# A change to a kernel

A Trainium2 kernel in raw Bass. Each change is traced through the code before it is run; then its result is given, and at the end why.

## The inputs

From the reference program:

~~~python
D_MODEL = 2048
BATCH = 1
SEQ = 256
DEPTH = 1
SB_HEADS = 8
SB_HEAD_DIM = 128
SB_WIDTH = SB_HEADS * SB_HEAD_DIM
MLA_HEADS = 8
MLA_NOPE_DIM = 128
MLA_ROPE_DIM = 64
MLA_V_DIM = 128
MLA_Q_RANK = 512
MLA_KV_RANK = 256
MLA_WIDTH = MLA_HEADS * MLA_V_DIM
MLA_QK_DIM = MLA_NOPE_DIM + MLA_ROPE_DIM
MIX_WIDTH = SB_WIDTH + MLA_WIDTH
ROPE_THETA = 10000.0
Q_BLOCK = 128
IN_PROJ_WIDTH = 3 * SB_WIDTH + MLA_Q_RANK + MLA_KV_RANK + MLA_ROPE_DIM
IN_SPLITS = [SB_WIDTH, 2 * SB_WIDTH, 3 * SB_WIDTH, 3 * SB_WIDTH + MLA_Q_RANK,
             3 * SB_WIDTH + MLA_Q_RANK + MLA_KV_RANK]
PEER_HEADS = 8
PEER_N_KEYS = 128
PEER_N_EXPERTS = PEER_N_KEYS * PEER_N_KEYS
PEER_QUERY_DIM = 256
PEER_HALF = PEER_QUERY_DIM // 2
PEER_TOPK = 16
PEER_CHUNK = 128
NORM_EPS = 1e-6
kernel_name = "hymba_sba_mla_peer_adaln_block"
_drawn_inputs = setup_inputs
def setup_inputs(seed: int = 0) -> dict:
    key = jax.random.key(seed)
    ks = jax.random.split(key, 24)
    f32 = jnp.float32
    D = D_MODEL
    def nrm(k, shape, scale):
        return jax.random.normal(k, shape, f32) * scale
    def gain(k, shape):
        return 1.0 + 0.02 * jax.random.normal(k, shape, f32)
    offset = jax.random.randint(ks[2], (BATCH, 1), 0, 1024, dtype=jnp.int32)
    positions = (offset + jnp.arange(SEQ, dtype=jnp.int32)[None, :]).astype(jnp.int32)
    return {
        "x": nrm(ks[0], (BATCH, SEQ, D), 1.0),
        "c": nrm(ks[1], (BATCH, D), 1.0),
        "positions": positions,
        "w_ada": nrm(ks[3], (DEPTH, D, 6 * D), D ** -0.5),
        "b_ada": nrm(ks[4], (DEPTH, 6 * D), 0.02),
        "norm1_g": gain(ks[5], (DEPTH, D)),
        "w_in": nrm(ks[6], (DEPTH, D, IN_PROJ_WIDTH), D ** -0.5),
        "mla_q_norm_g": gain(ks[7], (DEPTH, MLA_Q_RANK)),
        "w_uq": nrm(ks[8], (DEPTH, MLA_Q_RANK, MLA_HEADS * MLA_QK_DIM), MLA_Q_RANK ** -0.5),
        "mla_kv_norm_g": gain(ks[9], (DEPTH, MLA_KV_RANK)),
        "w_ukv": nrm(ks[10], (DEPTH, MLA_KV_RANK, MLA_HEADS * (MLA_NOPE_DIM + MLA_V_DIM)), MLA_KV_RANK ** -0.5),
        "out_norm_sba_g": gain(ks[11], (DEPTH, SB_WIDTH)),
        "out_norm_mla_g": gain(ks[12], (DEPTH, MLA_WIDTH)),
        "w_o": nrm(ks[13], (DEPTH, MIX_WIDTH, D), MIX_WIDTH ** -0.5),
        "norm2_g": gain(ks[14], (DEPTH, D)),
        "w_peer_q": nrm(ks[15], (DEPTH, D, PEER_HEADS * PEER_QUERY_DIM), D ** -0.5),
        "peer_keys1": nrm(ks[16], (DEPTH, PEER_HEADS, PEER_N_KEYS, PEER_HALF), PEER_HALF ** -0.5),
        "peer_keys2": nrm(ks[17], (DEPTH, PEER_HEADS, PEER_N_KEYS, PEER_HALF), PEER_HALF ** -0.5),
        "peer_u": nrm(ks[18], (DEPTH, PEER_N_EXPERTS, D), D ** -0.5),
        "peer_v": nrm(ks[19], (DEPTH, PEER_N_EXPERTS, D), PEER_HEADS ** -0.5),
        "final_norm_g": gain(ks[20], (D,)),
    }
def setup_inputs(seed=0):
    import zlib
    import numpy as np
    out = dict(_drawn_inputs(seed))
    spreads = {}
    factors = {'norm1_g': 3.943,
     'mla_q_norm_g': 8.0,
     'mla_kv_norm_g': 4.349,
     'out_norm_sba_g': 14.246,
     'out_norm_mla_g': 14.623,
     'norm2_g': 10.403,
     'final_norm_g': 8.47}
    for name, (base, spread) in spreads.items():
        noise = np.random.default_rng([zlib.crc32(name.encode()), seed]).standard_normal(out[name].shape)
        drawn = base * np.exp(spread * noise) if base else spread * noise
        out[name] = __import__('jax').numpy.asarray(drawn.astype(out[name].dtype))
    for name, factor in factors.items():
        out[name] = (out[name] * factor).astype(out[name].dtype)
    return out
~~~

## The kernel

This version passes the check below. Parts that the changes do not touch are left out, as marked.

~~~python
import math
from contextlib import ExitStack
import numpy as np
import concourse.bass as bass
from concourse import mybir
ALU = mybir.AluOpType
ACT = mybir.ActivationFunctionType
AX = mybir.AxisListType
F32 = mybir.dt.float32
F32R = mybir.dt.float32r
I32 = mybir.dt.int32
U32 = mybir.dt.uint32
P = 128
D = 2048
KC = D // P
T = 256
TT = T // P
H = 8
QR, KVR, ROPE, HALF = 512, 256, 64, 32
NK = 128
# ... lines 21 to 27 left out
KB = 1024
def build(nc, x, c, positions, w_ada, b_ada, norm1_g, w_in, mla_q_norm_g, w_uq, mla_kv_norm_g,
# ... lines 30 to 32 left out
    nc_sem = lambda name: ctx.enter_context(nc.semaphore(name))
    BASE = 16512
    A, B, C, E = BASE, BASE + 128 * KB, BASE + 172 * KB, BASE + 196 * KB
    def at(name, offset, shape, dtype=F32):
        return nc.alloc_sbuf_tensor_at(name, shape, dtype, offset=offset)
# ... lines 38 to 43 left out
    ring = [at(f"ring{s}", A + 32 * KB * s, [P, 32 * KB // 4]) for s in range(3)]
    xs = at("xs", A + 96 * KB, [P, TT, D])
    sbq = at("sbq", A + 96 * KB, [P, H, T])
    sbk = at("sbk", A + 104 * KB, [P, H, T])
    x2 = at("x2", A + 96 * KB, [P, TT, D])
    s_all = at("s_all", A + 96 * KB, [P, TT, 2 * H, NK])
    hT = at("hT", A + 112 * KB, [P, KC, T])
    mix = at("mix", A + 112 * KB, [P, 2 * H, T])
    h2T = at("h2T", A + 112 * KB, [P, KC, T])
    qnT = at("qnT", B, [P, H, T])
    knT = at("knT", B + 8 * KB, [P, H, T])
    vm = at("vm", B + 16 * KB, [P, TT, H * P])
    sbv = at("sbv", B + 24 * KB, [P, TT, H * P])
    qpeT = at("qpeT", B + 32 * KB, [P, H // 2, T])
    kpeT = at("kpeT", B + 36 * KB, [P, 2, T])
    tri = at("tri", B + 38 * KB, [P, P])
    mask_sb = at("mask_sb", B + 38 * KB + 512, [P, P])
    mask_mla = at("mask_mla", B + 39 * KB, [P, 3 * P])
    trig = at("trig", B + 40 * KB + 512, [P, 8, TT * HALF])
    lat = at("lat", C, [P, TT, QR + KVR + ROPE])
    cqT = at("cqT", C + 7 * KB, [P, QR // P, T])
    ckvT = at("ckvT", C + 11 * KB, [P, KVR // P, T])
    qpe = at("qpe", C + 13 * KB, [P, TT, H * ROPE])
    kpad = at("kpad", C + 17 * KB, [P, 2, TT, P])
    vrow = at("vrow", C, [P, 2, P])
    junk = at("junk", B, [P, D])
    acc = at("acc", C + 20 * KB, [P, 2, 512])
    za = [at(f"za{k}", C + 4608 * k, [P, 3, 384]) for k in range(2)]
    ma = [at(f"ma{k}", C + 9216 + 3072 * k, [P, 2, 384]) for k in range(2)]
# ... lines 73 to 79 stand in the diff
    acc4 = at("acc4", B + 40 * KB, [P, 2, 512])
    h2s = at("h2s", B, [P, KC, 2, T], F32R)
    kT = at("kT", B + 32 * KB, [P, 2 * H, P])
    pq = at("pq", B + 40 * KB, [P, 2, 2, T])
    hid = at("hid", A, [P, NTILES, T])
    uT = [at(f"uT{g}", B + 32 * KB + 2 * KB * g, [P, 512]) for g in range(4)]
    ulo = [at(f"ulo{g}", B + 32 * KB + 2 * KB * g, [P, 512], F32R) for g in range(4)]
    ubuf = [at(f"ubuf{s}", C + 8 * KB * s, [P, D]) for s in range(3)]
    wk = at("wk", A + 112 * KB, [P, 2, 2, NK])
    cand = at("cand", A + 114 * KB, [P, 2, TOPK * TOPK])
    oh = at("oh", A + 116 * KB, [P, 2 * TOPK, TOPK])
    tk_v = at("tk_v", A + 118 * KB, [P, 3, TOPK])
    tk_i = at("tk_i", A + 118 * KB + 192, [P, 3, TOPK], U32)
    tk_ab = at("tk_ab", A + 118 * KB + 384, [P, 2, TOPK], U32)
    tk_f = at("tk_f", A + 118 * KB + 512, [P, 4, TOPK])
    best = at("best", A + 119 * KB, [P, TT * H, TOPK])
    selT = at("selT", B + 32 * KB, [P, 3, T])
    oneh1 = at("oneh1", B, [P, 2, 4, NK])
    oneh2 = at("oneh2", B + 4 * KB, [P, 2, 4, NK])
    negT = at("negT", B + 8 * KB, [P, T])
    slot = at("slot", B + 9 * KB, [P, 2, 3])
# ... lines 101 to 106 stand in the diff
    yo = at("yo", A + 32 * KB, [P, TT, D])
    junk3 = at("junk3", A + 48 * KB, [P, 2, 512])
    ident = small("ident", [P, P])
    ones = small("ones", [P, P])
    iota = small("iota", [P, P])
# ... lines 112 to 115 left out
    cact = small("cact", [P, KC])
    a1c = small("a1c", [P, KC])
    a2q = small("a2q", [P, KC])
    sh2q = small("sh2q", [P, KC])
# ... lines 120 to 125 left out
    rt = at("rt", e_next[0], [P, 2, H * HALF])
    uhi = [at(f"uhi{g}", B + 40 * KB + 2 * KB * g, [P, 512], F32R) for g in range(2)]
# ... lines 128 to 131 left out
    x2_dram = nc.dram_tensor("x2_scratch", (P, TT * D), F32, kind="Internal").ap()
    g2_dram = nc.dram_tensor("g2_scratch", (1, D), F32, kind="Internal").ap()
    filled = [nc_sem(f"bank{b}_filled") for b in range(8)]
    emptied = [nc_sem(f"bank{b}_emptied") for b in range(8)]
    unit, used = {}, [0] * 8
    def plan(names, banks):
        for k, name in enumerate(names):
            b = banks[k % len(banks)]
            unit[name] = (b, used[b])
            used[b] += 1
# ... lines 142 to 148 left out
    def full(eng, name):
        b, o = unit[name]
        eng.wait_ge(filled[b], o + 1)
        return ps[:, b, :]
    def empty(ins, name):
        ins.then_inc(emptied[unit[name][0]], 1)
    def copied(eng, name):
        b, o = unit[name]
        eng.wait_ge(emptied[b], o + 1)
    class Steps:
        def __init__(self, name):
            self.sem, self.n = nc_sem(name), 0
        def add(self, ins):
            ins.then_inc(self.sem, 1)
            self.n += 1
            return self.n
        def wait(self, eng, n=None):
            eng.wait_ge(self.sem, self.n if n is None else n)
    vec_steps, act_steps, pool_steps = Steps("vector_steps"), Steps("scalar_steps"), Steps("gpsimd_steps")
    ada_view = w_ada[0].rearrange("(kc p) n -> p kc n", p=P)
    ring_loaded = [nc_sem(f"ring{s}_loaded") for s in range(3)]
    ring_loads = [[], [], []]
    ring_read = [[], [], []]
    item = {}
    ada_summed = nc_sem("ada_summed")
    ada_columns = nc_sem("ada_columns")
    def plan_load(name, slot, read_by, pieces=1):
        item[name] = (slot, len(ring_loads[slot]))
        ring_loads[slot].append((ring_loads[slot] or [0])[-1] + pieces)
        ring_read[slot].append(read_by)
    def load(eng, name, *pieces):
        slot, n = item[name]
        if n:
            eng.wait_ge(*ring_read[slot][n - 1])
        for dst, src in pieces:
            eng.dma_start(dst, src).then_inc(ring_loaded[slot], 16)
    def loaded(eng, name):
        slot, n = item[name]
        eng.wait_ge(ring_loaded[slot], 16 * ring_loads[slot][n])
        return ring[slot]
    def unit_read(name):
        return (filled[unit[name][0]], unit[name][1] + 1)
    KH = KC // 2
    HALVED = 8
    ada_part_loaded = [nc_sem(f"ada_part{a}_loaded") for a in range(2)]
    ada_half_summed = nc_sem("ada_half_summed")
    def ada_load(eng, k):
        slot = item[f"ada{k}"][0]
        load(eng, f"ada{k}", (ring[slot][:, :].rearrange("p (kc n) -> p kc n", kc=KC),
                              ada_view[:, :, 512 * k:512 * k + 512]))
    def ada_load_parts(eng, k, first=False):
        for a in range(2):
            if not first:
                eng.wait_ge(*((ada_half_summed, k - HALVED), (ada_summed, k))[a])
            eng.dma_start(ring[2][:, 4096 * a:4096 * a + 4096].rearrange("p (kc n) -> p kc n", kc=KH),
                          ada_view[:, KH * a:KH * a + KH, 512 * k:512 * k + 512]).then_inc(ada_part_loaded[a], 16)
    def ada_sum(k, acc=acc):
        dve = nc.vector
        a = acc[:, k % 2, :]
        if k < HALVED:
            w = loaded(dve, f"ada{k}")[:, :].rearrange("p (kc n) -> p kc n", kc=KC)
        else:
            w = ring[2][:, :].rearrange("p (kc n) -> p kc n", kc=KC)
        if k >= 2:
            dve.wait_ge(ada_columns, k - 1)
        for kc in range(KC):
            if k >= HALVED and kc % KH == 0:
                dve.wait_ge(ada_part_loaded[kc // KH], 16 * (k - HALVED + 1))
            if kc == 0:
                ins = nc.vector.tensor_scalar(a, w[:, 0, :], cact[:, 0:1], None, ALU.mult)
            else:
                ins = nc.vector.scalar_tensor_tensor(out=a, in0=w[:, kc, :], scalar=cact[:, kc:kc + 1],
                                                     in1=a, op0=ALU.mult, op1=ALU.add)
            if k >= HALVED and kc == KH - 1:
                ins.then_inc(ada_half_summed, 1)
                dve.wait_ge(ada_half_summed, k - HALVED + 1)
            elif kc < KC - 1:
                vec_steps.add(ins)
                vec_steps.wait(dve)
        ins.then_inc(ada_summed, 1)
    def ada_cols(k, acc=acc):
        pe = nc.tensor
        pe.wait_ge(ada_summed, k + 1)
# ... lines 232 to 234 left out
        ins.then_inc(ada_columns, 1)
    ada_bias = nc_sem("ada_bias_added")
    def ada_finish(part, count):
        nc.vector.wait_ge(ada_columns, 4 * (part + count))
        lo, hi = KC * part, KC * (part + count)
# ... lines 240 to 251 stand in the diff
    inv_freq = (np.float32(10000.0) ** (-np.arange(0, ROPE, 2, dtype=np.float32) / np.float32(ROPE))).astype(np.float32)
    with nc.Block() as block:
        @block.sync
        def _(sp):
            for k, vecs in enumerate((VA, VB)):
                for v, r, n in vecs:
                    sp.dma_start(vrow[r:r + n, k, :], v[0].rearrange("(r q) -> r q", q=P)).then_inc(vec_loaded, 16)
# ... lines 259 to 264 stand in the diff
                pool.dma_start(posi[:, :], positions[0].rearrange("(t p) -> p t", p=P)).then_inc(pos_loaded, 16)
            st_ = pool_steps
            st_.add(nc.gpsimd.memset(ident[:, :], 0.0))
            st_.add(nc.gpsimd.memset(ones[:, :], 1.0))
            st_.add(nc.gpsimd.memset(tri[:, :], 1.0))
# ... lines 270 to 285 left out
            st_.add(nc.gpsimd.iota(iota[:, :], [[1, P]], base=0, channel_multiplier=0,
                                   allow_small_or_imprecise_dtypes=True))
            st_.add(nc.gpsimd.iota(iota16[:, :], [[1, TOPK]], base=0, channel_multiplier=0,
# ... lines 289 to 300 left out
        def _(act):
            copied(act, "vecB")
            nc.scalar.activation(cact[:, :], vcB[:, 0:KC], ACT.Exp, scale=-1.0).then_inc(silu_exp, 1)
# ... lines 304 to 316 left out
        def _(dve):
            full(dve, "vecA")
            empty(nc.vector.tensor_copy(vcA[:, :], ps[:, unit["vecA"][0], 0:P]), "vecA")
            full(dve, "vecB")
            empty(nc.vector.tensor_copy(vcB[:, :], ps[:, unit["vecB"][0], 0:38]), "vecB")
            dve.wait_ge(silu_exp, 1)
            vec_steps.add(nc.vector.tensor_scalar_add(cact[:, :], cact[:, :], 1.0))
            vec_steps.wait(dve)
            vec_steps.add(nc.vector.reciprocal(cact[:, :], cact[:, :]))
            vec_steps.wait(dve)
            vec_steps.add(nc.vector.tensor_tensor(cact[:, :], cact[:, :], vcB[:, 0:KC], ALU.mult))
            vec_steps.wait(dve)
            for k in range(8):
                ada_sum(k)
                if k == 2:
                    dve.wait_ge(row_var, 1)
                    nc.vector.tensor_scalar(st[:, 2:4], st[:, 0:2], 1.0 / D, EPS, ALU.mult, ALU.add).then_inc(row_var, 1)
                    dve.wait_ge(row_std, 1)
                    nc.vector.reciprocal(st[:, 2:4], st[:, 2:4]).then_inc(row_rstd, 1)
            ada_finish(0, 2)
# ... lines 337 to 378 stand in the diff
    def group(eng, name, width, kc):
        return loaded(eng, name)[:, 0:kc * width].rearrange("p (kc n) -> p kc n", kc=kc)
    def contract(pe, name, half, lhs, rhs, kc):
        for k in range(kc):
            ins = nc.tensor.matmul(half, lhs(k), rhs(k), start=(k == 0), stop=(k == kc - 1))
        return ins
# ... lines 385 to 391 stand in the diff
        @block.gpsimd
        def _(pool):
            for k in range(8, 16):
                ada_load_parts(pool, k, first=(k == 8))
        @block.tensor
        def _(pe):
            for u in range(8):
                bank = take(pe, f"hT{u}")
# ... lines 400 to 403 left out
                fill(ins, f"hT{u}")
            for u in range(8):
                copied(pe, f"hT{u}")
            ada_next = [8]
            for name, _, width in IN_ITEMS:
                w = group(pe, name, width, KC)
                for i in range(2):
                    bank = take(pe, f"{name}_{i}")
                    if name[0] in "cv":
                        ins = contract(pe, name, bank[:, 0:width], lambda k: hT[:, k, P * i:P * i + P],
                                       lambda k: w[:, k, :], KC)
                    else:
                        for b in range(2):
                            ins = contract(pe, name, bank[:, T * b:T * b + T],
                                           lambda k: w[:, k, P * (2 * i + b):P * (2 * i + b) + P],
                                           lambda k: hT[:, k, :], KC)
                    fill(ins, f"{name}_{i}")
                if name != "cq":
# ... lines 422 to 544 left out
        def _(dve):
            v = vec_steps
            def step(ins):
                v.add(ins)
                v.wait(dve)
# ... lines 550 to 585 left out
            nc.vector.tensor_scalar(lm[:, 1, :], lm[:, 1, :], 1.0 / KVR, EPS, ALU.mult, ALU.add).then_inc(lat_var, 1)
# ... lines 587 to 596 left out
            k0 = QR + KVR
# ... lines 598 to 601 left out
            nc.vector.tensor_copy(kpad[:, 1, :, ROPE:P], kpad[:, 0, :, 0:ROPE]).then_inc(kpad_ready, 1)
            for k in range(10, 16):
                ada_sum(k)
            for t in range(TT):
# ... lines 606 to 617 left out
                nc.vector.tensor_tensor(q[:, :, HALF:ROPE], r1, r2, ALU.add).then_inc(qpe_ready, 1)
# ... lines 619 to 621 left out
    neg_abs, log_term, decay_ready, log_weight, weight_exp, weights_ready = map(
        nc_sem, ("neg_abs", "log_term", "decay_ready", "log_weight", "weight_exp", "weights_ready"))
    row_max, row_exp, probs_ready, squares_ready, squares_summed, x2_loaded = map(
        nc_sem, ("row_max", "row_exp", "probs_ready", "squares_ready", "squares_summed", "x2_loaded"))
# ... lines 626 to 631 left out
    with nc.Block() as block:
# ... lines 633 to 732 left out
        def _(dve):
            v = vec_steps
            def step(ins):
                v.add(ins)
                v.wait(dve)
            def begin(j):
                h, k = j // 2, (j // 2) % 2
                if j % 2 == 0:
# ... lines 741 to 744 left out
                    nc.vector.scalar_tensor_tensor(out=za[k][:, WEIGHT, :], in0=z, scalar=-1.0, in1=z,
                                                   op0=ALU.mult, op1=ALU.min).then_inc(neg_abs, 1)
                else:
# ... lines 748 to 756 left out
                    nc.vector.tensor_scalar(mxd[:, k, 2:4], mxd[:, k, 0:2], -MLA_SCALE, None, ALU.mult).then_inc(row_max, 1)
            def decay(j):
                h, k = j // 2, (j // 2) % 2
                if j % 2 == 0:
                    d = za[k][:, DECAY, :]
                    dve.wait_ge(log_term, h + 1)
                    step(nc.vector.scalar_tensor_tensor(out=d, in0=za[k][:, SCALED, :], scalar=0.0,
                                                        in1=za[k][:, WEIGHT, :], op0=ALU.max, op1=ALU.add))
                    nc.vector.tensor_tensor(diagonals(d), diagonals(d), mask_sb[:, :].unsqueeze(1).broadcast_to([P, 2, P]),
                                            ALU.mult).then_inc(decay_ready, 1)
            def second(j):
                h, k = j // 2, (j // 2) % 2
                if j % 2 == 0:
                    w = za[k][:, WEIGHT, :]
                    b = full(dve, f"r{j}")
                    empty(nc.vector.scalar_tensor_tensor(out=w, in0=b[:, 0:384], scalar=-1.0, in1=za[k][:, SCALED, :],
                                                         op0=ALU.mult, op1=ALU.add), f"r{j}")
                    copied(dve, f"r{j}")
                    nc.vector.tensor_scalar(w, w, 0.0, None, ALU.min).then_inc(log_weight, 1)
                else:
                    dve.wait_ge(row_exp, h + 1)
                    step(nc.vector.reciprocal(mxd[:, k, 6:8], mxd[:, k, 4:6]))
                    for i in range(TT):
                        s = ma[k][:, PROB, P * i:P * i + P * (i + 1)]
                        ins = nc.vector.tensor_scalar(s, s, mxd[:, k, 6 + i:7 + i], None, ALU.mult)
                    ins.then_inc(probs_ready, 1)
            def masked(j):
                h, k = j // 2, (j // 2) % 2
                if j % 2 == 0:
                    w = za[k][:, WEIGHT, :]
                    dve.wait_ge(weight_exp, h + 1)
                    nc.vector.tensor_tensor(diagonals(w), diagonals(w), mask_sb[:, :].unsqueeze(1).broadcast_to([P, 2, P]),
                                            ALU.mult).then_inc(weights_ready, 1)
            for k in range(JOBS + 5):
                for stage, j in steps(k, (1, decay), (2, second), (3, masked), (0, begin)):
# ... lines 792 to 798 stand in the diff
        return rows[:, t, :].rearrange("p (b a i) -> p a b i", a=4, i=QP)
    def in_quarters(rows, t):
        return rows[:, t, :].rearrange("p (a b i) -> p a b i", a=4, i=QP)
    def h2_evict(eng, u):
        bank = full(eng, f"h2T{u}")
        for k in range(2):
            ch = 2 * u + k
            if eng is nc.scalar:
                ins = nc.scalar.activation(h2T[:, ch, :], bank[:, T * k:T * k + T], ACT.Identity,
                                           bias=sh2q[:, ch:ch + 1], scale=a2q[:, ch:ch + 1])
            else:
                ins = nc.vector.tensor_scalar(h2T[:, ch, :], bank[:, T * k:T * k + T], a2q[:, ch:ch + 1],
                                              sh2q[:, ch:ch + 1], ALU.mult, ALU.add)
        empty(ins, f"h2T{u}")
# ... lines 813 to 820 stand in the diff
        @block.gpsimd
        def _(pool):
            for a in range(4):
                for r in range(4):
                    ins = nc.gpsimd.tensor_copy(quarter(sh2q, a, r), modc[QP * r:QP * r + QP, SH2 + 4 * a:SH2 + 4 * a + 4])
            ins.then_inc(sh2_ready, 1)
# ... lines 827 to 829 left out
        def _(pe):
            for g in range(4):
                bank = take(pe, f"gb{g}")
                for q in range(4):
                    col = modc[:, G1 + 4 * g + q:G1 + 4 * g + q + 1]
                    ins = nc.tensor.matmul(bank[:, P * q:P * q + P], col.broadcast_to([P, P]), ident[:, :], start=True, stop=True)
                fill(ins, f"gb{g}")
            for n in range(4):
                w = group(pe, f"w_o{n}", 512, KC)
                for t in range(TT):
                    bank = take(pe, f"w{n}_{t}")
                    for k in range(KC):
                        if n + t == 0:
                            pe.wait_ge(mix_ready, k + 1)
                        ins = nc.tensor.matmul(bank, mix[:, k, P * t:P * t + P], w[:, k, :], start=(k == 0), stop=(k == KC - 1))
# ... lines 845 to 848 left out
            for u in range(8):
                bank = take(pe, f"h2T{u}")
# ... lines 851 to 854 left out
                fill(ins, f"h2T{u}")
        @block.scalar
        def _(act):
            for g in range(4):
                b = full(act, f"gb{g}")
                empty(nc.scalar.copy(g1b[:, 512 * g:512 * g + 512], b), f"gb{g}")
# ... lines 861 to 870 left out
            nc.scalar.activation(st[:, 2:4], st[:, 2:4], ACT.Sqrt).then_inc(x2_std, 1)
            act.wait_ge(x2_rstd, 1)
            nc.scalar.activation(quartered(xs2, 0), in_quarters(x2, 0), ACT.Copy, scale=st[:, 2:3]).then_inc(xs2_act, 1)
            act.wait_ge(a2_ready, 1)
# ... lines 875 to 882 stand in the diff
            def step(ins):
                v.add(ins)
                v.wait(dve)
            for g in range(2):
                nc.vector.tensor_scalar(rs_g[:, g, :], ps[:, 6 - g, 0:T], 1.0 / (H * P), EPS, ALU.mult, ALU.add).then_inc(grp_var, 1)
            dve.wait_ge(grp_std, 1)
            step(nc.vector.reciprocal(rs_g[:, :, :], rs_g[:, :, :]))
            for h in range(2 * H):
                nc.vector.scalar_tensor_tensor(out=mix[:, h, :], in0=mix[:, h, :], scalar=vcB[:, 22 + h:23 + h],
                                               in1=rs_g[:, h // H, :], op0=ALU.mult, op1=ALU.mult).then_inc(mix_ready, 1)
            dve.wait_ge(x2_loaded, 16)
            copied(dve, "gb3")
            for m in range(8):
                n, t = m // 2, m % 2
                cols = slice(512 * n, 512 * n + 512)
                b = full(dve, f"w{n}_{t}")
                if m >= 2:
                    dve.wait_ge(x2_part, m - 1)
                empty(nc.vector.tensor_tensor(tmpo[:, m % 2, :], b, g1b[:, cols], ALU.mult), f"w{n}_{t}")
                copied(dve, f"w{n}_{t}")
# ... lines 903 to 906 left out
            step(nc.vector.reduce_sum(st[:, 0:2], st[:, 8:16].rearrange("p (t n) -> p t n", n=4), AX.X))
            nc.vector.tensor_scalar(st[:, 2:4], st[:, 0:2], 1.0 / D, EPS, ALU.mult, ALU.add).then_inc(x2_var, 1)
# ... lines 909 to 912 left out
            for a in range(4):
                for r in range(4):
                    o, i, cols = quarter(a2q, a, r), slice(QP * r, QP * r + QP), slice(4 * a, 4 * a + 4)
                    ins = nc.vector.scalar_tensor_tensor(out=o, in0=modc[i, SC2:SC2 + KC][:, cols], scalar=1.0,
                                                         in1=vcA[i, KC:2 * KC][:, cols], op0=ALU.add, op1=ALU.mult)
# ... lines 918 to 936 stand in the diff
    UP = 64
    def load_u_tile(eng, slot, tile):
        for a in range(4):
            eng.dma_start(ubuf[slot][QP * a:QP * a + QP, :].rearrange("q (s c) -> q s c", s=4), tile(a)).then_inc(u_loaded[slot], 16)
    v_view = peer_v[0].rearrange("(p j) d -> j p d", j=NTILES)
# ... lines 942 to 960 stand in the diff
                ada_load_parts(pool, k)
        @block.tensor
        def _(pe):
            pe.wait_ge(keys_loaded, 32)
            for u in range(4):
                bank = take(pe, f"kT{u}")
                for q in range(4):
                    ins = nc.tensor.transpose(bank[:, P * q:P * q + P], knat[:, u // 2, 4 * (u % 2) + q, :], ident[:, :])
                fill(ins, f"kT{u}")
            def query(u):
                w = group(pe, f"w_pq{u // 2}", 512, KC)
                bank = take(pe, f"p{u}")
                for s in range(2):
                    b = 2 * (u % 2) + s
                    ins = contract(pe, "", bank[:, T * s:T * s + T], lambda k: w[:, k, P * b:P * b + P],
                                   lambda k: h2T[:, k, :], KC)
                fill(ins, f"p{u}")
            def score(u):
                copied(pe, f"p{u}")
                bank = take(pe, f"sc{u}")
                for s in range(2):
                    for t in range(TT):
                        ins = nc.tensor.matmul(bank[:, P * (2 * s + t):P * (2 * s + t) + P], pq[:, u % 2, s, P * t:P * t + P],
                                               kT[:, H * s + u, :], start=True, stop=True)
                fill(ins, f"sc{u}")
            query(0)
            for u in range(4):
                copied(pe, f"kT{u}")
# ... lines 989 to 995 left out
            fill(nc.tensor.transpose(take(pe, "g2r")[0:KC, 0:P], modc[:, G2:G2 + KC], ident[:, :]), "g2r")
        @block.scalar
        def _(act):
            for u in range(4):
                b = full(act, f"kT{u}")
                empty(nc.scalar.copy(kT[:, 4 * u:4 * u + 4, :].rearrange("p h n -> p (h n)"), b), f"kT{u}")
            def query(u):
                b = full(act, f"p{u}")
                if u >= 2:
# ... lines 1005 to 1010 stand in the diff
                    query(u + 1)
                b = full(act, f"sc{u}")
                empty(nc.scalar.copy(s_all[:, :, 2 * u:2 * u + 2, :], b.rearrange("p (s t n) -> p t s n", s=2, t=TT)), f"sc{u}")
        @block.vector
# ... lines 1015 to 1023 stand in the diff
    FIRST, TURN, TOPK_TURNS, LAST = 2, 3, 2 * TT * H, 3
    TURNS = (NTILES - FIRST - LAST) // TURN
    assert FIRST + TURN * TURNS + LAST == NTILES
    POOL_LOW = (0, 1, 3)
    VEC_LOW = tuple(g for g in range(4) if g not in POOL_LOW)
    class Tile:
        def __init__(self, base, turn=0):
            self.base, self.turn = base, turn
            self.n = base + TURN * turn
            self.slot = base % 3
# ... lines 1034 to 1040 left out
    def low(eng, tile, g):
        eng.wait_ge(high_ready, tile.group(g) + 1)
        (nc.gpsimd if g in POOL_LOW else nc.vector).tensor_tensor(
            ulo[g][:, :], uT[g][:, :], uhi[g][:, :].bitcast(F32), ALU.subtract).then_inc(tile.low_ready(g)[0], 1)
    with nc.Block() as block:
        @block.sync
        def _(sp):
# ... lines 1048 to 1053 stand in the diff
            for j in range(3 + TURN * TURNS, NTILES):
                load_u(Tile(j))
            for j in range(3):
                sp.wait_ge(transposed, 4 * (NTILES - 3 + (j - NTILES) % 3 + 1))
                sp.dma_start(ubuf[j][:, :], v_view[j]).then_inc(v_loaded[j], 16)
        @block.tensor
        def _(pe):
            def multiply(tile, g):
# ... lines 1062 to 1064 left out
                bank = ps[:, 3 + tile.slot, 0:T]
                for q in range(4):
                    ch = 4 * g + q
                    for u, part in ((uhi, 0), (uhi, 1), (ulo, 0)):
                        ins = nc.tensor.matmul(bank, u[g][:, P * q:P * q + P], h2s[:, ch, part, :],
                                               start=(ch == 0 and u is uhi and part == 0), stop=(ch == KC - 1 and u is ulo))
# ... lines 1071 to 1082 left out
        def _(pool):
            def body(tile):
                for g in POOL_LOW:
                    low(pool, tile, g)
# ... lines 1087 to 1094 left out
        def _(act):
            def high(tile, g):
                act.wait_ge(transposed, tile.group(g) + 1)
                nc.scalar.copy(uhi[g][:, :], uT[g][:, :]).then_inc(high_ready, 1)
            def gelu(tile):
                act.wait_ge(multiplied, 4 * tile.n + 4)
                nc.scalar.activation(hid[:, bass.ds(tile.n, 1), :].rearrange("p o t -> p (o t)"),
                                     ps[:, 3 + tile.slot, 0:T], ACT.Gelu).then_inc(hid_ready, 1)
# ... lines 1103 to 1123 left out
        def _(dve):
            v = vec_steps
            def step(ins):
                v.add(ins)
                v.wait(dve)
            def transpose(tile, g):
                if g == 0:
                    dve.wait_ge(u_loaded[tile.slot], UP * (tile.base // 3 + 1 + tile.turn))
# ... lines 1132 to 1216 left out
            nc.vector.tensor_tensor(best[:, :, :], best[:, :, :], gsum[:, 0, :].unsqueeze(2).broadcast_to([P, TT * H, TOPK]),
                                    ALU.subtract).then_inc(best_shifted, 1)
# ... lines 1219 to 1221 left out
            nc.vector.tensor_tensor(gate[:, :, :], best[:, :, :], gsum[:, 1, :].unsqueeze(2).broadcast_to([P, TT * H, TOPK]),
                                    ALU.mult).then_inc(gate_ready, 1)
# ... lines 1224 to 1228 left out
    slots_turned, slots_ready, columns_negated, distance_ready, slot_copied, slot_seen = map(
        nc_sem, ("slots_turned", "slots_ready", "columns_negated", "distance_ready", "slot_copied", "slot_seen"))
    rows_ready, columns_ready, fourth_ready, gates_made, gated = map(
        nc_sem, ("rows_ready", "columns_ready", "fourth_ready", "gates_made", "gated"))
    GT = 4
    MINE = GT - 1
    with nc.Block() as block:
        @block.tensor
        def _(pe):
# ... lines 1238 to 1242 left out
            def gates(group, k, again):
# ... lines 1244 to 1248 left out
                for q in range(GT):
                    ins = nc.tensor.matmul(ps[:, 3 + k, P * q:P * q + P], oneh1[:, k, q, :], oneh2[:, k, q, :],
# ... lines 1251 to 1258 left out
        def _(pool):
            pool.wait_ge(slots_ready, 3)
            def fourth(group, k, again):
                if again:
                    pool.wait_ge(gates_made, group - 1)
                nc.gpsimd.tensor_copy(slot[:, k, :].unsqueeze(2), selT[:, :, bass.ds(GT * group + MINE, 1)])\
# ... lines 1265 to 1272 stand in the diff
                fourth(k, k, False)
            with pool.Fori(0, T // (2 * GT) - 1) as i:
                for k in range(2):
                    fourth(2 * i + 2 + k, k, True)
        @block.scalar
        def _(act):
# ... lines 1279 to 1281 left out
            def columns(group, k, again):
                if again:
                    act.wait_ge(gates_made, group - 1)
                for q in range(MINE):
                    ins = nc.scalar.activation(oneh2[:, k, q, :], iota[:, :], ACT.Abs, bias=negT[:, bass.ds(GT * group + q, 1)])
                ins.then_inc(distance_ready, 1)
                act.wait_ge(distance_ready, group + 1)
                nc.scalar.activation(oneh2[:, k, 0:MINE, :], oneh2[:, k, 0:MINE, :], ACT.Relu, bias=1.0, scale=-1.0)\
# ... lines 1290 to 1294 left out
                    columns(2 * i + 2 + k, k, True)
        @block.vector
        def _(dve):
            dve.wait_ge(slots_turned, 1)
            for b in range(3):
# ... lines 1300 to 1306 stand in the diff
                ins.then_inc(rows_ready, 1)
            def gating(group, k):
                dve.wait_ge(gates_made, group + 1)
                h = hid[:, :, bass.ds(GT * group, GT)].rearrange("p j t -> p t j")
                nc.vector.tensor_tensor(h, h, ps[:, 3 + k, :].rearrange("p (t j) -> p t j", t=GT), ALU.mult).then_inc(gated, 1)
# ... lines 1312 to 1319 left out
    v_high, v_low, h_high, h_low, down = map(nc_sem, ("v_high", "v_low", "hid_high", "hid_low", "down"))
    x2_back, g2_back, fg_loaded, y_scaled, y_added, y_squared, y_var, y_std, y_rstd, y_done, out_stored = map(
        nc_sem, ("x2_back", "g2_back", "fg_loaded", "y_scaled", "y_added", "y_squared", "y_var", "y_std", "y_rstd", "y_done", "out_stored"))
    VTURN, VFIRST = 6, 2
    class Down:
        def __init__(self, base, turn=0):
            self.base, self.turn, self.n = base, turn, base + VTURN * turn
            self.slot, self.buf, self.hbuf = base % 3, base % 2, base % 3
        def early(self, n):
            return isinstance(self.n, int) and self.n < n
    def down_tiles(eng, body):
        for j in range(VFIRST):
            body(Down(j))
        with eng.Fori(0, (NTILES - VFIRST) // VTURN) as i:
            for k in range(VTURN):
                body(Down(VFIRST + k, i))
    with nc.Block() as block:
        @block.sync
        def _(sp):
            def load_v(d):
                if not d.early(3):
                    sp.wait_ge(v_low, d.n - 2)
                    sp.dma_start(ubuf[d.slot][:, :], v_view[bass.ds(d.n, 1)].rearrange("o p d -> p (o d)"))\
                        .then_inc(v_loaded[d.slot], 16)
# ... lines 1344 to 1349 left out
            sp.dma_start(g2b[:, :], g2_dram.broadcast_to([P, D])).then_inc(g2_back, 16)
# ... lines 1351 to 1373 left out
        def _(act):
            def body(d):
                act.wait_ge(v_loaded[d.slot], 16 * (d.base // 3 + 1 + 2 * d.turn))
                if not d.early(2):
                    act.wait_ge(down, d.n - 1)
                nc.scalar.copy(vhi[:, d.buf, :], ubuf[d.slot][:, :]).then_inc(v_high, 1)
                nc.scalar.copy(asp[:, d.hbuf, 0, :], hid[:, bass.ds(d.n, 1), :].rearrange("p o t -> p (o t)")).then_inc(h_high, 1)
# ... lines 1381 to 1392 left out
        def _(dve):
            v = vec_steps
            def step(ins):
                v.add(ins)
                v.wait(dve)
            def body(d):
                dve.wait_ge(h_high, d.n + 1)
                nc.vector.tensor_tensor(asp[:, d.hbuf, 1, :], hid[:, bass.ds(d.n, 1), :].rearrange("p o t -> p (o t)"),
                                        asp[:, d.hbuf, 0, :].bitcast(F32), ALU.subtract).then_inc(h_low, 1)
# ... lines 1402 to 1409 left out
            for t in range(TT):
                for c in range(4):
                    cols = slice(512 * c, 512 * c + 512)
                    nc.vector.tensor_tensor(yo[:, t, cols], ps[:, 4 * t + c, :], g2b[:, cols], ALU.mult).then_inc(y_scaled, 1)
# ... lines 1414 to 1417 left out
                nc.vector.tensor_scalar(st[:, 2 + t:3 + t], st[:, t:t + 1], 1.0 / D, EPS, ALU.mult, ALU.add).then_inc(y_var, 1)
# ... lines 1419 to 1421 left out
                nc.vector.scalar_tensor_tensor(out=yo[:, t, :], in0=yo[:, t, :], scalar=st[:, 4 + t:5 + t], in1=fgb[:, :],
                                               op0=ALU.mult, op1=ALU.mult).then_inc(y_done, 1)
# ... lines 1424 to 1440 left out
~~~

## The check

Each version is built for the chip and then run in the instruction-level simulator with its race detector on. The run must end, and the outputs must be finite and agree with the reference within bounds. A version can fail by a data race, a semaphore race, a deadlock, NaN or inf, wrong values, a read of memory that it has not written, or a refusal by the build. The simulator fills memory that was never written with NaN and refuses most reads of bytes that still belong to an earlier tile. The race detector takes semaphore waits and drains, with what follows from them, as order. Queue order serves between TensorE's matmuls and transposes, except in the row-tile case below; on another engine it does not order a compute instruction's write after an earlier compute instruction's read, whatever the distance. It also counts as data races, when nothing orders them, two engines on one PSUM bank and 32-partition quadrant, reads included; two matmuls from different row tiles of one tiling mode into one bank and quadrant; and two Pool instructions in which different Q7 cores both read or both write the same 16 partitions, the cores being counted from each operand's start partition. A wait on an engine's compute instruction covers its earlier compute instructions. Most reads of SBUF or PSUM bytes last written under another tensor's name are refused, padding included.

## Change 1, to the kernel above

~~~diff
--- before.py
+++ after.py
@@ -73,7 +73,7 @@
     sq = at("sq", C + 9216 + 6144, [P, 2, T])
     xs2 = at("xs2", C, [P, TT, D])
     g1b = at("g1b", C + 16 * KB, [P, D])
-    knat = at("knat", C + 8 * KB, [P, 2, H, P])
+    knat = at("knat", B, [P, 2, H, P])
     rs_g = at("rs_g", B + 32 * KB, [P, 2, T])
     tmpo = at("tmpo", B + 34 * KB, [P, 2, 512])
     junk2 = at("junk2", B + 38 * KB, [P, 512])
@@ -101,6 +101,7 @@
     vhi = at("vhi", B, [P, 2, D], F32R)
     vlo = at("vlo", B + 16 * KB, [P, 2, D], F32R)
     asp = at("asp", B + 36 * KB, [P, 3, 2, T], F32R)
+    g2row = at("g2row", A + 124 * KB, [KC, P])
     x2r = at("x2r", A, [P, TT, D])
     g2b = at("g2b", A + 16 * KB, [P, D])
     fgb = at("fgb", A + 24 * KB, [P, D])
@@ -240,12 +241,42 @@
         nc.vector.tensor_tensor(modc[:, lo:hi], ps[:, 7, lo:hi], vcA[:, 32 + lo:32 + hi],
                                 ALU.add).then_inc(ada_bias, 1)
     SH1, SC1, G1, SH2, SC2, G2 = (KC * k for k in range(6))
+    n_in = H * P
+    IN_ITEMS = [("cq", 3 * n_in, 512), ("ckv", 3 * n_in + QR, KVR + ROPE),
+                ("q0", 0, 512), ("q1", 512, 512), ("k0", n_in, 512), ("k1", n_in + 512, 512),
+                ("v0", 2 * n_in, 512), ("v1", 2 * n_in + 512, 512)]
+    win_view = w_in[0].rearrange("(kc p) n -> p kc n", p=P)
+    def load_group(eng, name, view, col, width, kc):
+        slot = item[name][0]
+        load(eng, name, (ring[slot][:, 0:kc * width].rearrange("p (kc n) -> p kc n", kc=kc),
+                         view[:, :, col:col + width]))
     const_ready, vec_loaded, x_loaded, pos_loaded = map(nc_sem, ("const_ready", "vec_loaded", "x_loaded", "pos_loaded"))
     silu_exp, silu_ready, mod1_ready, row_var, row_std, row_rstd = map(
         nc_sem, ("silu_exp", "silu_ready", "mod1_ready", "row_var", "row_std", "row_rstd"))
     for k in range(8):
-        plan_load(f"ada{k}", k % 3, (ada_summed, k + 1))
+        plan_load(f"ada{k}", 1 + k % 2, (ada_summed, k + 1))
     plan(["vecA", "vecB"], [0, 1])
+    names = [f"hT{u}" for u in range(8)]
+    for name, _, _ in IN_ITEMS:
+        names += [f"{name}_{i}" for i in range(2)]
+    names += ["cqT0", "cqT1", "ckvT", "kpeT"] + [f"uq{u}" for u in range(4)] + ["qpe0", "qpe1"]
+    names += [f"kn{u}" for u in range(4)] + [f"vm{u}" for u in range(4)] + ["qpeT0", "qpeT1"]
+    plan(names, [2, 3, 4, 5, 6, 0, 1])
+    for k, (name, _, _) in enumerate(IN_ITEMS):
+        plan_load(name, k % 2, unit_read(f"{name}_1"))
+    plan_load("w_uq", 0, unit_read("qpe1"))
+    plan_load("w_ukv", 1, unit_read("vm3"))
+    attention_order = []
+    for k in range(2 * H + 4):
+        attention_order += [f"{kind}{k - lag}" for kind, lag in (("z", 0), ("r", 2), ("o", 4)) if 0 <= k - lag < 2 * H]
+    plan(attention_order, [0, 1, 2, 3, 4])
+    plan([f"gb{g}" for g in range(4)] + [f"w{n}_{t}" for n in range(4) for t in range(TT)]
+         + [f"h2T{u}" for u in range(8)] + [f"kT{u}" for u in range(4)] + ["p0"]
+         + [f"{w}{u + (w == 'p')}" for u in range(7) for w in ("p", "sc")] + ["sc7", "g2r"], [0, 1, 2, 3, 4])
+    for n in range(4):
+        plan_load(f"w_o{n}", n % 2, unit_read(f"w{n}_1"))
+    for n in range(4):
+        plan_load(f"w_pq{n}", n % 2, unit_read(f"p{2 * n + 1}"), pieces=4)
     x_view = x[0].rearrange("(t p) d -> p t d", p=P)
     VA = [(norm1_g, 0, 16), (norm2_g, 16, 16), (b_ada, 32, 96)]
     VB = [(c, 0, 16), (mla_q_norm_g, 16, 4), (mla_kv_norm_g, 20, 2), (out_norm_sba_g, 22, 8), (out_norm_mla_g, 30, 8)]
@@ -259,6 +290,8 @@
             sp.dma_start(xs[:, :, :], x_view).then_inc(x_loaded, 16)
             for k in range(8):
                 ada_load(sp, k)
+            name, col, width = IN_ITEMS[0]
+            load_group(sp, name, win_view, col, width, KC)
         @block.gpsimd
         def _(pool):
             with nc.allow_non_contiguous_dma(reason="256 positions"):
@@ -337,42 +370,12 @@
             dve.wait_ge(ada_bias, 1)
             nc.vector.scalar_tensor_tensor(out=a1c[:, :], in0=modc[:, SC1:SC1 + KC], scalar=1.0,
                                            in1=vcA[:, 0:KC], op0=ALU.add, op1=ALU.mult).then_inc(mod1_ready, 1)
-    n_in = H * P
-    IN_ITEMS = [("cq", 3 * n_in, 512), ("ckv", 3 * n_in + QR, KVR + ROPE),
-                ("q0", 0, 512), ("q1", 512, 512), ("k0", n_in, 512), ("k1", n_in + 512, 512),
-                ("v0", 2 * n_in, 512), ("v1", 2 * n_in + 512, 512)]
-    names = [f"hT{u}" for u in range(8)]
-    for name, _, _ in IN_ITEMS:
-        names += [f"{name}_{i}" for i in range(2)]
-    names += ["cqT0", "cqT1", "ckvT", "kpeT"] + [f"uq{u}" for u in range(4)] + ["qpe0", "qpe1"]
-    names += [f"kn{u}" for u in range(4)] + [f"vm{u}" for u in range(4)] + ["qpeT0", "qpeT1"]
-    plan(names, [2, 3, 4, 5, 6, 0, 1])
-    for k, (name, _, _) in enumerate(IN_ITEMS):
-        plan_load(name, k % 2, unit_read(f"{name}_1"))
-    plan_load("w_uq", 0, unit_read("qpe1"))
-    plan_load("w_ukv", 1, unit_read("vm3"))
-    attention_order = []
-    for k in range(2 * H + 4):
-        attention_order += [f"{kind}{k - lag}" for kind, lag in (("z", 0), ("r", 2), ("o", 4)) if 0 <= k - lag < 2 * H]
-    plan(attention_order, [0, 1, 2, 3, 4])
-    plan([f"gb{g}" for g in range(4)] + [f"w{n}_{t}" for n in range(4) for t in range(TT)]
-         + [f"h2T{u}" for u in range(8)] + [f"kT{u}" for u in range(4)] + ["p0"]
-         + [f"{w}{u + (w == 'p')}" for u in range(7) for w in ("p", "sc")] + ["sc7", "g2r"], [0, 1, 2, 3, 4])
-    for n in range(4):
-        plan_load(f"w_o{n}", n % 2, unit_read(f"w{n}_1"))
-    for n in range(4):
-        plan_load(f"w_pq{n}", n % 2, unit_read(f"p{2 * n + 1}"), pieces=4)
     lat_ms, lat_var, lat_std, lat_rstd, lat_normed, kpad_ready, trig_arg, trig_ready, qpe_ready = map(
         nc_sem, ("lat_ms", "lat_var", "lat_std", "lat_rstd", "lat_normed", "kpad_ready", "trig_arg", "trig_ready", "qpe_ready"))
-    win_view = w_in[0].rearrange("(kc p) n -> p kc n", p=P)
     wuq_view = w_uq[0].rearrange("(kc p) n -> p kc n", p=P)
     wukv_view = w_ukv[0].rearrange("(kc p) n -> p kc n", p=P)
     wo_view = w_o[0].rearrange("(kc p) n -> p kc n", p=P)
     wpq_view = w_peer_q[0].rearrange("(a b i) n -> a i b n", a=4, i=QP)
-    def load_group(eng, name, view, col, width, kc):
-        slot = item[name][0]
-        load(eng, name, (ring[slot][:, 0:kc * width].rearrange("p (kc n) -> p kc n", kc=kc),
-                         view[:, :, col:col + width]))
     def load_wpq(eng, n):
         w = ring[item[f"w_pq{n}"][0]][:, :].rearrange("p (b n) -> p b n", b=KC)
         load(eng, f"w_pq{n}", *((w[QP * a:QP * a + QP], wpq_view[a, :, :, 512 * n:512 * n + 512]) for a in range(4)))
@@ -385,7 +388,7 @@
     with nc.Block() as block:
         @block.sync
         def _(sp):
-            for name, col, width in IN_ITEMS:
+            for name, col, width in IN_ITEMS[1:]:
                 load_group(sp, name, win_view, col, width, KC)
             load_group(sp, "w_uq", wuq_view, 0, H * 192, QR // P)
             load_group(sp, "w_ukv", wukv_view, 0, 2 * n_in, KVR // P)
@@ -792,7 +795,8 @@
                     stage(j)
     grp_var, grp_std, mix_ready, x2_part, x2_squared, x2_var, x2_std, x2_rstd, xs2_act, xs2_vec = map(
         nc_sem, ("grp_var", "grp_std", "mix_ready", "x2_part", "x2_squared", "x2_var", "x2_std", "x2_rstd", "xs2_act", "xs2_vec"))
-    x2_stored, h2_high, a2_ready, sh2_ready = map(nc_sem, ("x2_stored", "h2_high", "a2_ready", "sh2_ready"))
+    x2_stored, h2_high, a2_ready, sh2_ready, keys_loaded = map(
+        nc_sem, ("x2_stored", "h2_high", "a2_ready", "sh2_ready", "keys_loaded"))
     def quarter(t, a, r):
         return t[QP * a:QP * a + QP, :].rearrange("p (q r) -> p r q", r=4)[:, r, :]
     def quartered(rows, t):
@@ -813,8 +817,10 @@
     with nc.Block() as block:
         @block.sync
         def _(sp):
-            for n in range(2, 4):
-                load_group(sp, f"w_o{n}", wo_view, 512 * n, 512, KC)
+            load_group(sp, "w_o2", wo_view, 512 * 2, 512, KC)
+            for s, k in enumerate((peer_keys1, peer_keys2)):
+                sp.dma_start(knat[:, s, :, :], k[0].rearrange("h n q -> n h q")).then_inc(keys_loaded, 16)
+            load_group(sp, "w_o3", wo_view, 512 * 3, 512, KC)
             load_wpq(sp, 0)
             sp.wait_ge(x2_part, 8)
             sp.dma_start(x2_dram, x2[:, :, :].rearrange("p t d -> p (t d)")).then_inc(x2_stored, 16)
@@ -875,8 +881,6 @@
             act.wait_ge(sh2_ready, 1)
             for u in range(0, 8, 2):
                 h2_evict(nc.scalar, u)
-                copied(act, f"h2T{u}")
-                nc.scalar.copy(h2s[:, 2 * u:2 * u + 2, 0, :], h2T[:, 2 * u:2 * u + 2, :]).then_inc(h2_high, 1)
         @block.vector
         def _(dve):
             v = vec_steps
@@ -918,19 +922,9 @@
             ins.then_inc(a2_ready, 1)
             dve.wait_ge(x2_rstd, 1)
             nc.vector.tensor_scalar(quartered(xs2, 1), in_quarters(x2, 1), st[:, 3:4], None, ALU.mult).then_inc(xs2_vec, 1)
-            def low(u):
-                c = slice(2 * u, 2 * u + 2)
-                v.add(nc.vector.tensor_tensor(h2s[:, c, 1, :], h2T[:, c, :], h2s[:, c, 0, :].bitcast(F32), ALU.subtract))
-            dve.wait_ge(a2_ready, 1)
-            dve.wait_ge(sh2_ready, 1)
             for u in range(0, 8, 2):
                 h2_evict(nc.vector, u + 1)
-                copied(dve, f"h2T{u + 1}")
-                step(nc.vector.tensor_copy(h2s[:, 2 * u + 2:2 * u + 4, 0, :], h2T[:, 2 * u + 2:2 * u + 4, :]))
-                low(u + 1)
-                dve.wait_ge(h2_high, u // 2 + 1)
-                low(u)
-    keys_loaded, g2_stored = nc_sem("keys_loaded"), nc_sem("g2_stored")
+    g2_stored = nc_sem("g2_stored")
     u_loaded = [nc_sem(f"u{s}_loaded") for s in range(3)]
     v_loaded = [nc_sem(f"v{s}_loaded") for s in range(3)]
     u_view = peer_u[0].rearrange("(s q j) (a c) -> j a q s c", j=NTILES, q=QP, a=4)
@@ -942,19 +936,15 @@
     with nc.Block() as block:
         @block.sync
         def _(sp):
-            for s, k in enumerate((peer_keys1, peer_keys2)):
-                sp.dma_start(knat[:, s, :, :], k[0].rearrange("h n q -> n h q")).then_inc(keys_loaded, 16)
             for n in range(1, 4):
                 load_wpq(sp, n)
             load_u_tile(sp, 0, lambda a: u_view[0, a])
-            full(sp, "kT3")
             load_u_tile(sp, 1, lambda a: u_view[1, a])
             sp.wait_ge(ada_columns, 24)
             load_u_tile(sp, 2, lambda a: u_view[2, a])
             copied(sp, "g2r")
-            sp.dma_start(g2_dram.rearrange("o (r q) -> (o r) q", q=P), rt[0:KC, 0, 0:P]).then_inc(g2_stored, 16)
+            sp.dma_start(g2_dram.rearrange("o (r q) -> (o r) q", q=P), g2row[:, :]).then_inc(g2_stored, 16)
             sp.wait_ge(x2_stored, 16)
-            sp.wait_ge(g2_stored, 16)
         @block.gpsimd
         def _(pool):
             for k in range(20, 24):
@@ -1005,6 +995,8 @@
                     full(act, f"sc{u - 2}")
                 empty(nc.scalar.copy(pq[:, u % 2, :, :].rearrange("p s t -> p (s t)"), b), f"p{u}")
             query(0)
+            for u in range(8):
+                nc.scalar.copy(h2s[:, 2 * u:2 * u + 2, 0, :], h2T[:, 2 * u:2 * u + 2, :]).then_inc(h2_high, 1)
             act.wait_ge(x2_stored, 16)
             for u in range(H):
                 if u + 1 < H:
@@ -1015,9 +1007,13 @@
         def _(dve):
             for k in range(20, 24):
                 ada_sum(k)
+                for u in range(2 * (k - 20), 2 * (k - 20) + 2):
+                    dve.wait_ge(h2_high, u + 1)
+                    c = slice(2 * u, 2 * u + 2)
+                    vec_steps.add(nc.vector.tensor_tensor(h2s[:, c, 1, :], h2T[:, c, :], h2s[:, c, 0, :].bitcast(F32), ALU.subtract))
             ada_finish(5, 1)
             b = full(dve, "g2r")
-            empty(nc.vector.tensor_copy(rt[0:KC, 0, 0:P], b[0:KC, 0:P]), "g2r")
+            empty(nc.vector.tensor_copy(g2row[:, :], b[0:KC, 0:P]), "g2r")
     transposed, high_ready, multiplied, hid_ready = map(nc_sem, ("u_transposed", "u_high_ready", "u_multiplied", "hid_ready"))
     vec_low_ready, pool_low_ready = nc_sem("u_low_ready_by_vector"), nc_sem("u_low_ready_by_gpsimd")
     best_shifted, best_exp, gate_ready = map(nc_sem, ("best_shifted", "best_exp", "gate_ready"))
@@ -1048,6 +1044,7 @@
             def load_u(tile):
                 sp.wait_ge(transposed, 4 * (tile.n - 2))
                 load_u_tile(sp, tile.slot, lambda a: u_view[bass.ds(tile.n, 1), a].rearrange("o q s c -> (o q) s c"))
+            sp.wait_ge(g2_stored, 16)
             with sp.Fori(0, TURNS) as i:
                 for k in range(TURN):
                     load_u(Tile(3 + k, i))
@@ -1265,8 +1262,9 @@
                     .then_inc(slot_copied, 1)
                 pool.wait_ge(slot_copied, group + 1)
                 pool.sem_inc(slot_seen, 1)
-                nc.gpsimd.tensor_scalar(oneh1[:, k, MINE, :], iota[:, :], slot[:, k, 0:1], slot[:, k, 2:3],
-                                        ALU.is_equal, ALU.mult)
+                if k == 0:
+                    nc.gpsimd.tensor_scalar(oneh1[:, k, MINE, :], iota[:, :], slot[:, k, 0:1], slot[:, k, 2:3],
+                                            ALU.is_equal, ALU.mult)
                 nc.gpsimd.tensor_scalar(oneh2[:, k, MINE, :], iota[:, :], slot[:, k, 1:2], None, ALU.is_equal)\
                     .then_inc(fourth_ready, 1)
             for k in range(2):
@@ -1300,7 +1298,7 @@
                 nc.vector.tensor_copy(selT[:, b, :], ps[:, b, 0:T]).then_inc(slots_ready, 1)
             dve.wait_ge(slots_ready, 3)
             def rows(group, k):
-                for q in range(MINE):
+                for q in range(MINE + k):
                     t = GT * group + q
                     ins = nc.vector.tensor_scalar(oneh1[:, k, q, :], iota[:, :], selT[:, 0, bass.ds(t, 1)],
                                                   selT[:, 2, bass.ds(t, 1)], ALU.is_equal, ALU.mult)
~~~

### Trace

1. The diff, hunk by hunk.
 - `knat` (8 KiB) moves from C+8K to B.
 - `g2row` [16,128] is new at A+124K.
 - The plans, `IN_ITEMS`, `win_view` and `load_group` move earlier. ada0..7 go to slots 1 and 2, and `cq` is loaded at the end of the first block.
 - The second block loads `IN_ITEMS[1:]`.
 - `keys_loaded` is created earlier. The key loads go between w_o2 and w_o3 in the out-projection block.
 - ACT loses its `h2s` copies there.
 - DVE loses `low`, the `h2s` copies, `dve.wait_ge(a2_ready, 1)` and `dve.wait_ge(sh2_ready, 1)`.
 - The query block loses the key loads, `full(sp, "kT3")` and the `g2_stored` wait. The g2 row goes through `g2row`.
 - ACT makes eight `h2s` high parts and DVE makes the low parts between ada sums.
 - The `g2_stored` wait moves to the next block.
 - In the gate block `oneh1[:, 1, 3]` passes from Pool to DVE.

2. Can `cq` overwrite an ada tile? With `1 + k % 2`, slot 1 takes ada0,2,4,6 and slot 2 takes ada1,3,5,7. Slot 0 holds nothing, so `cq` has n=0 and needs no read wait. `ckv` in slot 1 has n=4 and waits ada_summed >= 7, which is ada6. q0 in slot 0 has n=1 and waits for the fill of cq_1. ada2 waits ada_summed >= 1, and ada7 waits for ada5, ada_summed >= 6. The ring 2 parts from k=8 start after the block in which DVE sums ada7. `loaded` for `cq` asks for 16, one DMA. The relative order of the `plan` calls is unchanged, so bank ordinals stay. This closes.

3. Does `knat` at B collide? It spans B..B+8K, under `h2s` channels 0 to 3 (2 KiB each). In the out-projection block `rs_g`, `tmpo` and `junk2` start at B+32K or above, and the early `h2s` writes are gone. Attention's `qnT` belongs to an earlier block. In the query block PE waits `keys_loaded` 32 and transposes. ACT then does `full(act, "kT3")` before `query(0)` and before the first `h2s` write. That wait covers every transpose, and DVE's low parts wait for `h2_high`. Closed.

4. Does dropping `full(sp, "kT3")` expose C+8K? u tile 1 writes C+8K..C+16K. `knat` is no longer there and `xs2` belongs to the previous block. Tile 2 writes C+16K..C+24K over `acc` at C+20K and still waits `ada_columns` 24. Closed.

5. The `h2s` counts: ACT increments `h2_high` for u=0..7, to 8. DVE after k=20 waits 1 and 2, after k=21 waits 3 and 4, and after k=23 waits 7 and 8. ACT reaches these copies after kT0..3 and p0, none of which needs a sum in the printed lines. No cycle appears here.

6. `g2row` lies under `h2T` channel 12. Could DVE's write meet an older read? DVE's last low parts (u=6,7, channels 12 to 15) come before `ada_finish(5, 1)`, whose add increments `ada_bias`. The g2r transpose reads that `modc`; its wait stands in the omitted lines 989 to 995. PE's queries come before it in TensorE order, and DVE's own `h2_high` waits cover ACT's reads. The name is written by DVE before the DMA, which follows `copied(sp, "g2r")`. The later writer is `hid` tile 124. SP waits `g2_stored` before loading any tile from 3 on, so that gelu is ordered behind the DMA through loading, transposing and multiplying. Closed on the printed chain.

7. Gate block: for k=0 Pool still makes `oneh1[:, 0, 3]`. For k=1 DVE runs q=0..3 and increments `rows_ready` on the last. With group 1, t = 7; with the last group 63, t = 255, in range. `oneh2` slot 3 stays with Pool in both halves, and `fourth_ready` still counts one per group. The column DVE now writes shares the reuse regime of its q=0..2 columns. The operands are the same kinds as the neighbouring columns. Nothing printed goes wrong.

8. Now the waits that went with the removed block. DVE's new sequence is: the a2q loop with `ins.then_inc(a2_ready, 1)`, `dve.wait_ge(x2_rstd, 1)`, the `xs2` scale with `xs2_vec`, then `h2_evict(nc.vector, 1)`, 3, 5, 7. The eviction is `nc.vector.tensor_scalar(h2T[...], bank, a2q[:, ch:ch + 1], sh2q[:, ch:ch + 1], ...)`. It reads two small tensors, so each needs a writer ordered before it.

9. Is `a2q` ordered? DVE writes it itself, and the Trainium skill's Vector engine page warns that a DVE instruction can read a scalar operand written just before as stale, without a semaphore. Here `full(dve, "h2T1")` waits for PE's transposes of `xs2`. They need `xs2_vec`, incremented by a DVE instruction after the a2q writes; PE's wait is in omitted lines, but the data demands it. Through it `a2q` is covered.

10. Is `sh2q` ordered? Its writer is Pool: 16 `nc.gpsimd.tensor_copy(quarter(sh2q, a, r), ...)`, then `ins.then_inc(sh2_ready, 1)`. The printed waiters were ACT and DVE; only ACT's is left. ACT increments `xs2_act` before `act.wait_ge(a2_ready, 1)` and `act.wait_ge(sh2_ready, 1)`, so `xs2_act` carries nothing about Pool.

11. Could bank recycling bring the order? The list over banks 0..4 is gb0..3 in 0,1,2,3; w tiles in 4,0,1,2,3,4,0,1; h2T0..7 in 2,3,4,0,1,2,3,4. h2T5 takes bank 2 after ACT empties h2T0, which comes after ACT's `sh2_ready` wait, so u=5 is covered. h2T1 in bank 3 follows w2_0, emptied by DVE, and h2T3 in bank 0 follows w3_0, also emptied by DVE. Neither path passes through Pool or ACT's wait. So evictions 1 and 3 read `sh2q` columns 2, 3, 6, 7 with no printed edge from Pool's writes.

12. Could another edge exist? Lines 845 to 848 and 851 to 854 (PE) and 909 to 912 (DVE) are omitted. Their visible purposes are the `xs2` waits, the transposes and the reciprocal, and none needs `sh2q`. Pool probably finishes early in time, since DVE has eight projection tiles first, so values would likely be right. The race detector asks for order, however, not luck.

13. Forecast: the ring, key, g2 and gate moves hold on the printed lines. The fault met first is the unordered pair between Pool's writes of `sh2q` and DVE's reads in `h2_evict(nc.vector, 1)`, present on every schedule. A data race is expected; the remaining doubt is an unseen wait in the omitted lines.

Verdict before the run: it fails with a data race (chance of passing: 13 in 100).

### Result

The version failed with a data race.

~~~text
RaceCondition: Single-core race (core 0)
READ(sh2q_137) without proper synchronization with prior op WRITE(sh2q_137) which is Pool instruction #72, but this READ is only synchronized with Pool instructions through #69.
Prior Instruction I-2434 :  PL TensorCopy out=[dt.float32@sh2q_137_set+2:[[16, 32], [4, 4]]] in=[dt.float32@modc_133_set+6192:[[96, 32], [1, 4]]] 
Current Instruction I-2980 : DVE TensorScalarPtr wait:S[bank3_filled]>=19 out=[dt.float32@h2T_59_set+512:[[4096, 128], [1, 256]]] in=[dt.float32@ps_set+1536:[[4096, 128], [1, 256]], dt.float32@a2q_136_set+2:[[16, 128], [1, 1]], dt.float32@sh2q_137_set+2:[[16, 128], [1, 1]]] op0=AluOpType.mult reverse0=False op1=AluOpType.add reverse1=False apply_transpose=False is_tensor_scalar_addr=False is_scalar_tensor_tensor=False is_tensor_tensor_scan=False negate_second_output=False 
~~~

## Trying a fix

Steps 10 and 11 found this. Pool #72, I-2434, writes `sh2q_137` at +2. DVE I-2980 reads it, writing `h2T_59_set+512`, channel 2, so `h2T1`. Its wait `bank3_filled>=19` reaches Pool only through #69. DVE needs back its dropped `sh2_ready` wait.

~~~diff
--- before.py
+++ after.py
@@ -923,4 +923,5 @@
             dve.wait_ge(x2_rstd, 1)
             nc.vector.tensor_scalar(quartered(xs2, 1), in_quarters(x2, 1), st[:, 3:4], None, ALU.mult).then_inc(xs2_vec, 1)
+            dve.wait_ge(sh2_ready, 1)
             for u in range(0, 8, 2):
                 h2_evict(nc.vector, u + 1)
~~~

`sh2_ready` is incremented by Pool's last copy into `sh2q`, so its wait covers all sixteen before any DVE eviction. DVE has already issued the `xs2_vec` instruction, and the wait stands where it stood before, so no new cycle shows. `a2q` stays ordered through `xs2_vec` and the bank fill, if PE waits for it as is likely. The risk is a second fault hidden behind the first, in the key, `h2s`, g2 or gate moves, whose omitted waits cannot be checked. Chance of passing: 83 in 100.

The patched version passed the check.

The run confirms that `dve.wait_ge(sh2_ready, 1)` ends the race and that the kernel then passes; the patched version was not run on a chip. It cures the fault, and gives up only DVE's freedom to start evictions 1 and 3 before Pool's copies end. Moving ACT's `sh2_ready` wait ahead of its `xs2_act` instruction is another place; it was not run, and it rests on a wait of PE for `xs2_act` in the left-out lines. PE's wait for `xs2_vec` was guessed from left-out lines. No run tested the other moves alone.

## Why change 1 failed

The rule, given in the check and on the Trainium skill's architecture page: engines run independently, and a read of shared memory needs a path of semaphore waits or drains from the other engine's write. Before the change DVE's own `dve.wait_ge(sh2_ready, 1)`, ahead of its evictions, gave that path. On a chip a stale shift is possible, although Pool likely finishes during the eight projection tiles.

The trace in hindsight. The forecast was right, by the true cause. Steps 8, 10 and 11 decided it: the waits deleted along with the low-part block, an `xs2_act` that precedes ACT's `sh2_ready` wait, and bank recycling that reaches u=5 but neither u=1 nor u=3. Step 9 inferred PE's wait on `xs2_vec` from left-out lines, and step 12 guessed at the rest of them and at Pool's timing. The message settles the doubt about an unseen wait: none ordered Pool's write before DVE's read. The patched version carries the ring, key, g2 and gate moves, so those closures hold together in the simulator.

To carry over. When a block of work is moved away from an engine, list the semaphore waits deleted with it and check each against the operands that the remaining instructions still read, per-partition scale and bias included. Another engine's wait helps only if an increment made after it reaches the reader.
